# A change to a kernel

A Trainium2 kernel in Tile. Each change is traced through the code before it is run; then its result is given, and at the end why.

## The inputs

From the reference program:

~~~python
D_MODEL = 1024
BATCH = 1
SEQ = 256
DEPTH = 2
GRID_W = 64
CTX_LEN = 256
N_EVEN = (DEPTH + 1) // 2
N_ODD = DEPTH // 2
HEAD_DIM = 64
BLK = 128
A_HEADS = 4
A_DIM = 128
A_WIDTH = A_HEADS * A_DIM
A_CHUNK = 64
B_HEADS = 8
B_KV = 2
B_WIN = 128
C_HEADS = 8
C_KV = 2
D_HEADS = 8
NA_ROWS = 8
NA_COLS = 16
MIX_WIDTH = A_WIDTH + B_HEADS * HEAD_DIM
D_FF = 2816
ROPE_THETA = 10000.0
EPS = 1e-6
NEG = -1e30
EVEN_SPLITS = (A_WIDTH, A_WIDTH, A_WIDTH, A_WIDTH, 4 * A_HEADS, B_HEADS * HEAD_DIM, B_KV * HEAD_DIM, B_KV * HEAD_DIM)
ODD_SPLITS = (C_HEADS * HEAD_DIM, C_KV * HEAD_DIM, C_KV * HEAD_DIM, D_HEADS * HEAD_DIM, D_HEADS * HEAD_DIM, D_HEADS * HEAD_DIM)
EVEN_COLS = sum(EVEN_SPLITS)
ODD_COLS = sum(ODD_SPLITS)
f32 = jnp.float32
PLE_DIM = 256
BLOCK = 128
N_MIXERS = 3
LN_EPS = 1e-5
DEEPNORM_ALPHA = (2 * DEPTH) ** 0.25
DEEPNORM_BETA = (8 * DEPTH) ** -0.25
A_GROUPS = ((128, 1), (512, 4), (2048, 16))
A_HEADS_2 = D_MODEL // HEAD_DIM
B_KV_HEADS = 2
C_N_SEL = 16
def setup_inputs(seed=0):
    out = dict(first_inputs(seed))
    for name, value in second_inputs(seed + 1).items():
        if name != "x":
            out[name + "_2"] = value
    return out
def setup_inputs(seed=0):
    import zlib
    import numpy as np
    out = dict(_drawn_inputs(seed))
    spreads = {}
    factors = {'ada_b': 2.951,
     'norm_g': 8.0,
     'ffn_conv_b': 8.0,
     'mlstm_head_g': 8.0,
     'swa_qk_g': 8.0,
     'swa_sink': 8.0,
     'gqa_qk_g': 8.0,
     'na_qk_g': 8.0,
     'na_rpb': 8.0,
     'b_sinks_2': 8.0}
    for name, (base, spread) in spreads.items():
        noise = np.random.default_rng([zlib.crc32(name.encode()), seed]).standard_normal(out[name].shape)
        drawn = base * np.exp(spread * noise) if base else spread * noise
        out[name] = jnp.asarray(drawn.astype(out[name].dtype))
    for name, factor in factors.items():
        out[name] = (out[name] * factor).astype(out[name].dtype)
    return out
~~~

## The kernel

This version passes the check below. Parts that the changes do not touch are left out, as marked.

~~~python
from contextlib import ExitStack
import numpy as np
import concourse.bacc as _bacc
import concourse.bass as bass
import concourse.tile as _tile
from concourse import mybir
from concourse._compat import with_exitstack
F32 = mybir.dt.float32
F32R = mybir.dt.float32r
BF16 = mybir.dt.bfloat16
AF = mybir.ActivationFunctionType
ALU = mybir.AluOpType
# ... lines 13 to 22 left out
FPARTS = ((0, 4), (4, 4), (8, 4), (12, 4), (16, 4), (20, 2))
C_ADAB = 0
C_NG = C_ADAB + 96
C_CW = C_NG + 32
C_CB = C_CW + 264
# ... lines 28 to 46 left out
T_PS = 2688
T_NC = 2816
T_NS = 2944
T_NAM = 3072
T_RF = 3136
T_RB = 3648
T_MF = 4160
T_MB = 4672
T_SW1 = 5184
T_SW2 = 5312
# ... lines 57 to 62 stand in the diff
    i = np.arange(128)
    t[:, T_ID:T_ID + 128] = np.eye(128)
    t[:, T_J:T_J + 128] = np.eye(128)[::-1]
    t[:, T_TRIF:T_TRIF + 512] = np.tile(np.where(i[:, None] <= i[None, :], 0, NEG), (1, 4))
    t[:, T_TRIB:T_TRIB + 512] = np.tile(np.where(i[:, None] >= i[None, :], 0, NEG), (1, 4))
    tok = np.arange(256)
    f32 = np.float32
    freq = f32(10000.0) ** (-np.arange(0, 32, 2, dtype=f32) / f32(32))
    ar = (tok // 64).astype(f32)[:, None] * freq[None]
    ac = (tok % 64).astype(f32)[:, None] * freq[None]
    ang = np.concatenate([ar, ar, ac, ac], -1)
# ... lines 74 to 84 left out
    for b in range(2):
        s = slice(128 * b, 128 * b + 128)
        m = np.concatenate([g0[s], g1[s][:, s], g2[s][:, s]], -1)
# ... lines 88 to 90 left out
    cn = np.concatenate([np.cos(an), np.cos(an)], -1)
    sn = np.concatenate([-np.sin(an), np.sin(an)], -1)
# ... lines 93 to 113 left out
def _plan():
    p = []
    def cols(name, c0, cn=256, k0=0, kn=8, kind="g", at=0):
        p.append((kind, name, k0, kn, c0, cn, at))
    def ada(l, j, c):
        cols(("ada_w", l), 1024 * j + 256 * c, kind=("a", l, j, c))
    def adas(l, js):
        return [(l, j, c) for j in js for c in range(4)]
# ... lines 122 to 134 left out
    def ffn(l):
        for i, fp in enumerate(FPARTS):
            up(l, *fp)
            if i:
                down(l, *FPARTS[i - 1])
        down(l, *FPARTS[-1])
    def spread(extra, start, tail=0, skip=0):
        q = list(extra)
        body = p[start:]
        del p[start:]
        for i, x in enumerate(body):
            p.append(x)
            if i >= skip and len(q) > tail:
                ada(*q.pop(0))
        while q:
            ada(*q.pop(0))
# ... lines 151 to 158 left out
    n = len(p)
    for c0 in (2576, 2064, 2320, 0, 256, 1024, 1280):
        cols(e, c0, at=0 if c0 < 1024 else W_N)
    spread(adas(0, (2, 4)), n)
    n = len(p)
    cols(e, 1536)
    cols(e, 1792)
    wout(0, 1)
    wout(0, 0)
# ... lines 168 to 186 stand in the diff
            for s in range(3):
                cols(a, 3072 * g + 1024 * s + 256 * hg, at=W_N)
        cols(a, 9216 + 256 * hg, at=W_T)
    for half in range(2):
        for n in range(2):
            cols(("a_w_out_2", 0), 512 * n, 512, 4 * half, 4, at=W_T)
    cols(("ple_w_proj_2", 0), 0, 1024, 0, 2, at=W_T)
    for n in range(4):
        cols(("ple_w_gate_2", 0), 256 * n, at=W_T)
    b = ("b_w_in_2", 0)
    cols(b, 1024, at=W_N)
# ... lines 198 to 205 left out
        cols(("ple_w_gate_2", 1), 256 * n, at=W_T)
    return p
def _subs(kn, cn):
    if kn == 8:
        return [(4 * i, 4, 0, cn) for i in range(2)]
    return [(0, kn, cn // 2 * i, cn // 2) for i in range(2)]
class _Pipe:
    def __init__(self):
        self.pending, self.live = [], []
# ... lines 215 to 220 stand in the diff
        for d in self.later:
            d[0] -= cost
        while self.later and self.later[0][0] <= 0:
            self.later.pop(0)[1]()
    def flush(self):
        while self.later:
            self.later.pop(0)[1]()
    def add(self, stages, early=False):
        if not self.pending and not self.live:
            self.credit = 0.0
        self.pending.append((early, stages))
    def slot(self):
        for u in list(self.live):
            u.pop(0)()
            if not u:
                self.live.remove(u)
        if self.pending:
            early, u = self.pending.pop(0)
            if not early:
                self.flush()
# ... lines 241 to 246 stand in the diff
        if self.credit >= self.pace:
            self.credit = min(self.credit - self.pace, self.pace)
            self.slot()
    def settle(self, pending, total):
        while len(self.pending) > pending or len(self.pending) + len(self.live) > total:
            self.slot()
    def drain(self):
        self.settle(0, 0)
class _Rows:
    def __init__(self, pool):
        self.pool = pool
    def tile(self, shape, dt=F32, **kw):
        es = 2 if dt is BF16 else 4
        n = int(np.prod(shape[1:]))
        t = self.pool.tile([128, -(-n * es // 512) * 512 // es], dt, **kw)
        v = t[0:shape[0], 0:n]
        if len(shape) == 3:
            v = v.rearrange("p (a b) -> p a b", a=shape[1])
        elif len(shape) == 4:
            v = v.rearrange("p (a b c) -> p a b c", a=shape[1], b=shape[2])
        elif len(shape) == 5:
            v = v.rearrange("p (a b c d) -> p a b c d", a=shape[1], b=shape[2], c=shape[3])
        return v
class _K:
    def __init__(self, ctx, tc, aps, out, stop=None, dbg=None):
        self.ctx, self.tc, self.nc = ctx, tc, tc.nc
        self.aps, self.out = aps, out
# ... lines 274 to 276 left out
        pool = lambda n, b, **kw: ctx.enter_context(tc.tile_pool(name=n, bufs=b, **kw))
# ... lines 278 to 281 left out
        self.raw_p = rows("raw", 2)
        self.wp = rows("whl", 4)
        self.wx = None
        self.pool_lo = 0
# ... lines 286 to 288 left out
        self.pipe = _Pipe()
# ... lines 290 to 300 left out
    def nm(self, s):
        self.n += 1
        return f"{s}_{self.n}"
    def psum(self, tag, shape, bufs=None):
        kw = {} if bufs is None else {"bufs": bufs}
        n = int(np.prod(shape[1:]))
        t = self.ps.tile([128, 512], F32, tag=tag, name=self.nm(tag), **kw)
# ... lines 308 to 324 left out
    def e(self, *shape):
        n = int(np.prod(shape))
        v = self.tm.tile([128, 512], F32, tag="e", name=self.nm("e"))[:, 0:n]
        if len(shape) == 2:
            v = v.rearrange("p (a b) -> p a b", a=shape[0])
        elif len(shape) == 3:
            v = v.rearrange("p (a b c) -> p a b c", a=shape[0], b=shape[1])
        elif len(shape) == 4:
            v = v.rearrange("p (a b c d) -> p a b c d", a=shape[0], b=shape[1], c=shape[2])
        return v
    def ptile(self, tag):
        return self.ap.tile([128, 512], F32, tag=tag, name=self.nm(tag))
    def small(self, shape, tag):
        return self.sm.tile(list(shape), F32, tag=tag, name=self.nm(tag))
    def wraw(self):
        t = self.raw_p.tile([128, 2048], F32, tag="raw", name=self.nm("raw"))
        self.nc.sync.dma_start(t, self.aps["w"][self.wi])
        self.wi += 1
        return t
    def split(self, raw, kn, cn, at=0):
# ... lines 345 to 347 left out
        hi = p.tile([128, 1152], F32R, tag="hi", name=self.nm("whi"))[:, at:at + 1024]
        lo = p.tile([128, 1152], F32R, tag="lo", name=self.nm("wlo"))[:, at:at + 1024]
        nc.scalar.copy(hi, raw)
        if self.pool_lo and self.ws % self.pool_lo == 0:
            nc.gpsimd.tensor_tensor(lo, raw, hi.bitcast(F32), op=ALU.subtract)
        else:
            nc.vector.tensor_sub(lo, raw, hi.bitcast(F32))
        return tuple(t.rearrange("p (k c) -> p k c", k=kn) for t in (hi, lo))
    def prefetch(self, n):
        while len(self.ready) < n and self.wi < len(self.plan):
            kind, name, k0, kn, c0, cn, at = self.plan[self.wi]
            raw = self.wraw()
            if kind != "g":
                self.ready.append((kind, raw.rearrange("p (k c) -> p k c", k=kn)))
                continue
            W = []
            for x, (a, ka, b, cb) in enumerate(_subs(kn, cn)):
                W.append(self.split(raw[:, 1024 * x:1024 * x + 1024], ka, cb, at) + (a, ka, b, cb))
            self.ready.append((kind, W))
    def w(self):
        while True:
            self.prefetch(1)
            kind, W = self.ready.pop(0)
# ... lines 371 to 374 left out
    def flush_ada(self):
        while True:
            self.prefetch(1)
            if not self.ready or self.ready[0][0] == "g":
                self.pipe.flush()
                return
            kind, W = self.ready.pop(0)
# ... lines 382 to 391 left out
    def gemm_t(self, W, X, n, evac, k0=0, parts=None, hooks=()):
        sl = lambda m: slice(128 * m, 128 * m + 128)
        parts = parts or [(0, n)]
        if W[0][2] != W[1][2]:
            ms = W[0][5] // 128
            accs = [self.pg(128, n) for _ in range(ms)]
            for i, (a, b) in enumerate(parts):
                Xp = [t[:, :, a:b] for t in X]
                for x in range(2):
                    for m in range(ms):
                        self.mm_t(accs[m][:, a:b], W[x], sl(m), Xp, k0, x == 0, x == 1)
                        self.pipe.advance(3 * W[x][3] * (b - a))
                        if x and i == len(parts) - 1:
                            evac(m, accs[m])
                        self.pipe.tick(3 * W[x][3] * (b - a))
        else:
            hooks = list(hooks)
            for i, (a, b) in enumerate(parts):
                Xp = [t[:, :, a:b] for t in X]
                for x in range(2):
                    for m in range(W[x][5] // 128):
                        acc = self.pg(128, n)
                        self.mm_t(acc[:, a:b], W[x], sl(m), Xp, k0, True, True)
                        self.pipe.advance(3 * W[x][3] * (b - a))
# ... lines 416 to 419 left out
                        if hooks and i == len(parts) - 1:
                            hooks.pop(0)()
                        self.pipe.tick(3 * W[x][3] * (b - a))
            for h in hooks:
                h()
    def gemm_n(self, W, X, tb, out):
        nc = self.nc
        s = slice(tb * 128, tb * 128 + 128)
# ... lines 428 to 434 left out
        self.pipe.advance(24 * out.shape[-1])
        self.pipe.tick(24 * out.shape[-1])
    def constants(self):
        nc, cst = self.nc, self.cst
        a = self.aps
# ... lines 440 to 443 left out
        self.cols = cst.tile([128, C_N], F32, name="cols")
# ... lines 445 to 449 left out
        nc.scalar.activation(th, ct, AF.Tanh, scale=0.5)
        nc.vector.tensor_scalar(th, th, 0.5, 0.5, op0=ALU.mult, op1=ALU.add)
# ... lines 452 to 459 left out
        self.side = dict(l0=(0, 0, 1, 0), l1=(0, 0, 1, 0), a=(0, 0, 1, 0), b=(0, 0, 0, 0))
        self.to_act, self.rope_pool, self.lo_pool, self.norm_pool = self.side["l0"]
        self.H = [cst.tile([128, KD, 512], F32R, name=f"H{i}") for i in range(2)]
        self.rows = cst.tile([128, R_N], F32, name="rows")
        self.mod = [cst.tile([128, 6, 2, 8], F32, name=f"mod{l}") for l in range(2)]
# ... lines 465 to 472 left out
    def ada(self, kind, raw, now=False):
        nc = self.nc
        _, l, j, c = kind
        acc = self.po(128, 256) if now else self.pg(128, 256)
        for k in range(KD):
            g = 32 * (k % 4)
            nc.tensor.matmul(acc[g:g + 32], self.sc[:, k, :], raw[:, k], start=(k < 4), stop=(k >= 4))
        self.pipe.tick(2048)
# ... lines 481 to 485 left out
        def fin():
# ... lines 487 to 490 left out
            nc.vector.tensor_reduce(red, tp.rearrange("p q (g m) -> p q m g", g=4)[:, :, 0:2, :], axis=AX.X, op=ALU.add)
            o = self.mod[l][:, j, :, 2 * c:2 * c + 2].rearrange("p t q -> p q t")
            a0 = C_ADAB + 48 * l + 8 * j + 2 * c
            nc.vector.tensor_tensor(o, red, self.cols[:, a0:a0 + 2].unsqueeze(2).to_broadcast([128, 2, 2]), op=ALU.add)
            if j in (1, 4):
                g = C_NG + 16 * l + 8 * (j // 3) + 2 * c
                nc.vector.scalar_tensor_tensor(o, o, 1.0, self.cols[:, g:g + 2].unsqueeze(2).to_broadcast([128, 2, 2]),
                                               op0=ALU.add, op1=ALU.mult)
        if now:
# ... lines 500 to 505 stand in the diff
        acc, n, k = st
        sq = acc if k == 0 else self.e(n)
        if square:
            self.nc.scalar.activation(sq, src, AF.Square)
        elif k == 0:
            self.nc.vector.tensor_copy(sq, src)
        else:
            sq = src
        if k:
# ... lines 515 to 554 left out
    def modulate(self, l, w, segs, H, bc, h0=0, ks=range(KD)):
# ... lines 556 to 558 left out
        for k in ks:
# ... lines 560 to 562 left out
            for a, b, t in segs:
                sl = slice(a - t0, b - t0)
                A = self.mod[l][:, 3 * w + 1, t, k:k + 1]
                B = self.mod[l][:, 3 * w, t, k:k + 1]
                nc.scalar.activation(H[0][:, k, h0 + a - t0:h0 + b - t0], xr[:, sl], AF.Identity, bias=B, scale=A)
                nc.gpsimd.tensor_scalar(fu[:, sl], xr[:, sl], A, B, op0=ALU.mult, op1=ALU.add)
            nc.vector.tensor_sub(H[1][:, k, h0:h0 + n], fu, H[0][:, k, h0:h0 + n].bitcast(F32))
    def hilo(self, hi, lo, src, scale=None, pool=False):
        nc = self.nc
        if scale is None:
# ... lines 573 to 577 left out
        else:
            nc.scalar.activation(hi, src, AF.Copy if isinstance(scale, float) else AF.Identity, scale=scale)
            nc.vector.scalar_tensor_tensor(lo, src, scale, hi.bitcast(F32), op0=ALU.mult, op1=ALU.subtract)
    def dump(self, name, src, parts=None):
        if name in self.dbg:
            for sl, src in parts or [(slice(None), src)]:
                self.nc.sync.dma_start(self.dbg[name][:, sl], src)
def _mlstm_gates(K, hp, pool, dp, g):
    nc = K.nc
    gb = K.cols[:, C_GB:C_GB + 1]
    ws = [K.ptile("P") for _ in range(3)] + [K.ptile("PT") for _ in range(3)]
# ... lines 589 to 591 left out
    rst = [K.e(512) for _ in range(2)]
# ... lines 593 to 595 left out
    nc.vector.scalar_tensor_tensor(e1, f, -1.0, f, op0=ALU.mult, op1=ALU.max)
    nc.scalar.activation(e1, e1, AF.Exp, scale=-1.0)
    nc.scalar.activation(e1, e1, AF.Ln, bias=1.0)
    nc.vector.scalar_tensor_tensor(lf, f, 0.0, e1, op0=ALU.min, op1=ALU.subtract)
    for x, (of, ob) in enumerate(((T_RF, T_RB), (T_MF, T_MB))):
        nc.sync.dma_start(rst[x][0:32], K.tab_d[0:32, of:of + 512])
        nc.sync.dma_start(rst[x][32:36], K.tab_d[32:36, ob:ob + 512])
    a, b = slice(0, 32), slice(32, 36)
    nc.vector.tensor_tensor_scan(F[a], rst[0][a], lf[a], 0.0, ALU.mult, ALU.add)
    nc.vector.tensor_tensor_scan(F[b, ::-1], rst[0][b, ::-1], lf[b, ::-1], 0.0, ALU.mult, ALU.add)
# ... lines 606 to 621 left out
    nc.scalar.activation(fl, fl, AF.Exp, scale=-1.0)
# ... lines 623 to 634 left out
    cols = pool.tile([128, 14, 36], F32, name="mcols")
# ... lines 636 to 643 left out
    K.pipe.defer(40000, turn)
# ... lines 645 to 647 left out
class _Head:
    def __init__(self, K, pool, h, st, qT, kT, vN, tri):
        self.K, self.pool, self.h, self.st = K, pool, h, st
        self.qT, self.kT, self.vN, self.tri = qT, kT, vN, tri
        self.W, self.offs = [], []
    def rows(self):
        K = self.K
        self.m = []
        for d in range(2):
            r = self.h + 32 * d
            m = self.pool.tile([128, 512], F32, tag="mrow", name=K.nm("mrow"), bufs=4)
            K.nc.scalar.dma_start(m, self.st["Md"][r:r + 1, :].to_broadcast([128, 512]))
            self.m.append(m)
    def weights(self):
        K, nc, st = self.K, self.K.nc, self.st
        v = lambda t: t.rearrange("p (b s) -> p b s", b=4)
        for d in range(2):
# ... lines 665 to 668 left out
            pos = {blk: p for p, blk in enumerate(st["order"][d])}
            Wt = self.pool.tile([128, 1280], F32, tag="wt", name=K.nm("wt"), bufs=4)
            off = {}
            n = 0
            for i in range(4):
                for j in range(4):
# ... lines 675 to 678 left out
                    src, sg = (md, 1.0) if i == j else (m, -1.0)
                    nc.scalar.activation(Wt[:, n:n + 128], src[:, 128 * j:128 * j + 128], AF.Exp,
                                         bias=st["cols"][:, c, r:r + 1], scale=sg)
                    n += 128
            self.W.append(Wt)
            self.offs.append(off)
    def scores(self, i):
        K, nc, h = self.K, self.K.nc, self.h
# ... lines 687 to 689 left out
        for d in range(2):
            runs = []
            for j in range(4):
# ... lines 693 to 696 left out
                else:
                    runs.append([j, j + 1])
# ... lines 699 to 702 left out
    def out(self, j):
        K, nc, h, st = self.K, self.K.nc, self.h, self.st
        if j == 0:
            self.hn = self.pool.tile([128, 4, 128], F32, tag="hn", name=K.nm("hn"), bufs=2)
# ... lines 707 to 709 left out
        for d in range(2):
            iis = [i for i in range(4) if (i, j) in self.offs[d]]
            for x, i in enumerate(iis):
# ... lines 713 to 716 left out
        nc.vector.scalar_tensor_tensor(dn, o[:, :, 128], -1.0, st["cols"][:, 10 + j, h:h + 33:32], op0=ALU.mult,
# ... lines 718 to 721 left out
        nc.scalar.activation(hn[:, j], o[:, 0, 0:128], AF.Identity, scale=rc[:, 0:1])
        nc.vector.scalar_tensor_tensor(hn[:, j], o[:, 1, 0:128], rc[:, 1:2], hn[:, j], op0=ALU.mult, op1=ALU.add)
        junk = self.pool.tile([128, 128], F32, tag="junk", name=K.nm("junk"), bufs=2)
        nc.scalar.activation(junk, hn[:, j], AF.Square, accum_out=self.ssq[:, j:j + 1])
    def norm(self):
        K, nc = self.K, self.K.nc
        ms = K.small([128, 4], "hms")
        nc.vector.tensor_scalar(ms, self.ssq, 1.0 / 128.0, EPS, op0=ALU.mult, op1=ALU.add)
# ... lines 730 to 732 left out
    def turn(self, ta):
        K, nc, h = self.K, self.K.nc, self.h
# ... lines 735 to 737 left out
        nc.vector.scalar_tensor_tensor(self.qT[:, h], ta[:, h], 1.0, hT, op0=ALU.add, op1=ALU.mult)
def _heads(K, hd, gate, mixb, mul, segs):
    nc = K.nc
    def step(acc, W, s, X, k, first, last):
        hi, lo = W[0:2]
        nc.tensor.matmul(acc, hi[:, k % 4, s], X[0][:, k], start=first, stop=False)
        nc.tensor.matmul(acc, hi[:, k % 4, s], X[1][:, k], start=False, stop=False)
        nc.tensor.matmul(acc, lo[:, k % 4, s], X[0][:, k], start=False, stop=last)
        K.pipe.advance(1536)
    def filler():
        for c in range(2):
            W = K.w()
# ... lines 750 to 756 left out
        for c in range(2):
            W = K.w()
# ... lines 759 to 772 left out
        for _ in range(n):
# ... lines 774 to 810 left out
def _score(K, out, q, k, stop=True):
    K.nc.tensor.matmul(out, q[0], k[0], start=True, stop=False)
    K.nc.tensor.matmul(out, q[1], k[1], start=False, stop=stop)
def _rms8(K, ps, n, mul=None):
# ... lines 815 to 842 left out
def _attn_pair(K, nk, q, k, vv, ocol, post=None, scale=None, nscale=None, nsink=None, sink=None, masks=None, bias=None,
               idm=None, ident=None, early=False):
# ... lines 845 to 899 left out
def _unit(K, probs, kb, vv, ocol, ident, post, early=False):
# ... lines 901 to 918 left out
                u["T"].append(K.ptile("PT")[:, 0:128 * kb].rearrange("p (b q) -> p b q", b=kb))
# ... lines 920 to 923 left out
                    nc.vector.tensor_copy(u["T"][e], tp)
# ... lines 925 to 930 left out
                nc.tensor.matmul(o[64 * e:64 * e + 64], vv(e, b), u["T"][e][:, b], start=(b == 0), stop=(b == kb - 1))
# ... lines 932 to 936 left out
        self.K, self.shape, self.t = K, shape, None
# ... lines 938 to 941 left out
def _begin(K, H, segs, kT):
    nc, tc = K.nc, K.tc
    main = K.raw_p
    with tc.tile_pool(name="raw0", bufs=5, reuse_waits="tile") as rp:
        rp = _Rows(rp)
        def load():
            kind = K.plan[K.wi][0]
            K.raw_p = rp
            raw = K.wraw()
            K.raw_p = main
            return kind, raw.rearrange("p (k c) -> p k c", k=KD)
        A = [load(), load()]
        raw = [K.wraw()]
        gr = main.tile([128, 2048], F32, tag="raw", name="agw")[:, 0:1024]
        nc.sync.dma_start(gr, K.aps["agw"])
        A += [load() for _ in range(3)]
        bc = rp.tile([128, 512], F32, tag="bc0", name="bc0", bufs=1)
        K.rstd(segs, bc)
        W = {}
        def split(i, x):
            W[i, x] = K.split(raw[i][:, 1024 * x:1024 * x + 1024], 4, 256)
        split(0, 0), split(0, 1)
        gw = [rp.tile([128, 1024], F32R, tag=f"gw{i}", name=f"gw{i}", bufs=1) for i in range(2)]
        K.hilo(gw[0], gw[1], gr)
        gw = [t.rearrange("p (k c) -> p k c", k=KD) for t in gw]
        acc = [K.pg(128, 512) for _ in range(3)] + [K.pscore(128, 512)]
# ... lines 968 to 972 left out
        for c in range(5):
            if c < 4:
                for _ in range(2):
                    K.ada(*A.pop(0), True)
                if c == 0:
                    A.append(load())
                    raw.append(K.wraw())
                if c < 2:
                    A.append(load())
                K.modulate(0, 0, segs, H, bc, 0, (2 * c, 2 * c + 1))
                if c == 1:
                    split(1, 0)
# ... lines 985 to 987 left out
            for x in range(2):
                for m in range(2):
                    hi, lo = W[(c - 1) // 2, x]
                    s = slice(128 * m, 128 * m + 128)
                    for k in ks:
                        mm(acc[2 * x + m], hi[:, k % 4, s], lo[:, k % 4, s], k)
                if c == 2 and x == 0:
                    split(1, 1)
# ... lines 996 to 999 left out
        for m in range(4):
            nc.scalar.activation(kT[:, m], acc[m], AF.Copy, scale=128.0 ** -0.5)
    return ga
def _layer0(K):
    nc, tc = K.nc, K.tc
    cols, rows = K.cols, K.rows
    segs = ((0, 256, 1), (256, 512, 0))
    with tc.tile_pool(name="h0", bufs=1, reuse_waits="tile") as hp, ExitStack() as es:
        hp = _Rows(hp)
        H = K.H
        pool = _Rows(es.enter_context(tc.tile_pool(name="l0", bufs=1, reuse_waits="tile")))
        dp = es.enter_context(tc.tile_pool(name="md", bufs=1, space=bass.MemoryType.DRAM))
        kT = pool.tile([128, 4, 512], F32R, tag="kT", name="kT").bitcast(F32)
        ga = _begin(K, H, segs, kT)
        nc.sync.dma_start(rows, K.aps["rows"].partition_broadcast(128))
# ... lines 1015 to 1019 left out
        with tc.tile_pool(name="att0", bufs=4, reuse_waits="tile") as ap, tc.tile_pool(name="swa", bufs=1, reuse_waits="tile") as sp:
# ... lines 1021 to 1030 left out
            nc.vector.tensor_scalar(nsink, rows[:, R_SINK:R_SINK + 8], -1.0, None, op0=ALU.mult)
            def swa(q, pr, t, o):
                kvh = pr // 2
                h2 = slice(2 * pr, 2 * pr + 2)
# ... lines 1035 to 1038 left out
                _attn_pair(K, nk, [[q["T"][e][:, pr, 128 * t:128 * t + 128]] * 2 for e in range(2)],
# ... lines 1040 to 1048 left out
            K.pipe.pace = 7000
# ... lines 1050 to 1060 left out
            W = K.w()
            values(0, W, 0)
            values(0, W, 1)
            K.pipe.drain()
        with tc.tile_pool(name="mls", bufs=1, reuse_waits="tile") as mp:
# ... lines 1066 to 1073 left out
            nc.vector.tensor_scalar(hg2, cols[:, C_HG:C_HG + 4], 0.5, None, op0=ALU.mult)
# ... lines 1075 to 1079 left out
            W = K.w()
# ... lines 1081 to 1088 left out
            if K.stop == "mix0":
                for x in range(2):
                    K.dump("mix0" + "l" * x, None, [(slice(0, 4), mixa[x].bitcast(F32)),
                                                    (slice(4, 8), mixb[x].bitcast(F32))])
# ... lines 1093 to 1100 left out
def _ple_proj(K, pool, l):
# ... lines 1102 to 1104 left out
    nc.sync.dma_start(pr, K.aps["p"][l])
# ... lines 1106 to 1108 left out
    K.gemm_t(K.w(), (ph, pl), 256, lambda m, g: nc.scalar.activation(pp[:, m], g, AF.Copy, scale=0.5))
    return pp
def _wout(K, l, mix, segs, k0=0, parts=None, st=None, hooks=()):
    nc = K.nc
    t0 = segs[0][0]
    def evac(m, g, lo=0, hi=512):
        for a, b, t in segs:
# ... lines 1116 to 1118 left out
            nc.vector.scalar_tensor_tensor(x, g[:, a - t0:b - t0], K.mod[l][:, 2, t, m:m + 1], x, op0=ALU.mult,
# ... lines 1120 to 1125 left out
def _ffn(K, l, segs, st, nxt=None):
    nc, tc, cols = K.nc, K.tc, K.cols
    t0, n = segs[0][0], segs[-1][1] - segs[0][0]
    ns = n // 256
    with tc.tile_pool(name=f"f{l}", bufs=1, reuse_waits="tile") as pool, tc.tile_pool(name=f"fw{l}", bufs=3, reuse_waits="tile") as wx:
        pool, wx = _Rows(pool), _Rows(wx)
        H = [h[:, :, t0:t0 + n] for h in K.H]
        split = len(segs) > 1
# ... lines 1134 to 1137 left out
        cb = cols[:, C_CB + 44 * l:C_CB + 44 * l + 44]
        nc.vector.tensor_scalar(hw[:, 0:3], cw[:, :, 22:44], 0.5, None, op0=ALU.mult)
        nc.vector.tensor_scalar(hw[:, 3], cb[:, 22:44], 0.5, None, op0=ALU.mult)
        def conv(g, w0, w1, w2, b):
            y = K.e(n)
            nc.scalar.activation(y, g, AF.Identity, bias=b, scale=w1)
            yv = y.rearrange("p (s t) -> p s t", s=ns)
            gv = g.rearrange("p (s t) -> p s t", s=ns)
            nc.vector.scalar_tensor_tensor(yv[:, :, 1:], gv[:, :, :-1], w0, yv[:, :, 1:], op0=ALU.mult, op1=ALU.add)
            nc.vector.scalar_tensor_tensor(yv[:, :, :-1], gv[:, :, 1:], w2, yv[:, :, :-1], op0=ALU.mult, op1=ALU.add)
            return y
        parts = {}
        K.wx = wx
        def glu(f, Gh, Gl, fi, gate, val):
            th = K.e(n)
            nc.scalar.activation(th, gate, AF.Tanh, scale=0.5)
            nc.vector.scalar_tensor_tensor(gate, th, 1.0, gate, op0=ALU.add, op1=ALU.mult)
            nc.vector.tensor_mul(val, gate, val)
            K.hilo(Gh[:, fi], Gl[:, fi], val)
        def up(i):
            f0, fn = FPARTS[i]
            G = pool.tile([128, 2, 4, n], F32R, tag="G", name=K.nm("G"), bufs=2)
            parts[i] = (G[:, 0], G[:, 1])
            for s in range(fn // 2):
                gates = {}
                def eg(m, g):
                    f = f0 + 2 * s + m
                    gates[m] = conv(g, cw[:, 0, f:f + 1], cw[:, 1, f:f + 1], cw[:, 2, f:f + 1], cb[:, f:f + 1])
# ... lines 1166 to 1169 left out
                first = ((256, 512), (0, 256)) if split and i == 0 and s == 0 else None
                K.gemm_t(K.w(), H, n, eg, 0, first)
                K.gemm_t(K.w(), H, n, ev)
        def down(i, st=None):
            fn = FPARTS[i][1]
            def evac(m, g, lo=0, hi=512):
                for a, b, t in segs:
                    if a - t0 < lo or b - t0 > hi:
                        continue
                    x = K.xt[:, m, a:b]
                    nc.vector.scalar_tensor_tensor(x, g[:, a - t0:b - t0], K.mod[l][:, 5, t, m:m + 1], x,
                                                   op0=ALU.mult, op1=ALU.add)
                    if st:
                        K.stat_add(st[t], x)
            cuts = ((256, 512), (0, 256)) if split and fn < 4 else None
            for c in range(2 if fn == 4 else 1):
# ... lines 1186 to 1195 stand in the diff
        down(len(FPARTS) - 1, nst)
        K.lookahead = 1
        K.wx = None
        K.flush_ada()
    K.dump(f"x{l}", K.xt)
    return nst
def _kv_gqa(K, pool, W, H, g, cs, sn, order):
    nc = K.nc
    C, S = _gain_tables(K, pool, g, cs, sn, K.nm("kg"))
    v = pool.tile([128, 4, 128], F32, name=K.nm("v"))
    kt = pool.tile([128, 2048], F32R, tag="kT2", name=K.nm("kT2"))
    kT = [kt[:, 1024 * i:1024 * i + 1024].rearrange("p (h k) -> p h k", h=2) for i in range(2)]
    rk = pool.tile([128, 2, 4], F32, name=K.nm("rk"))
    for t in order:
# ... lines 1210 to 1233 left out
        def turn(t, out):
# ... lines 1235 to 1238 left out
            sl = slice(256 * t, 256 * t + 256)
            K.hilo(kT[0][:, :, sl], kT[1][:, :, sl], tp.rearrange("p h b q -> p h (b q)"))
        K.pipe.defer(14000, lambda t=t, out=out: turn(t, out))
    return dict(kT=kT, v=v)
def _q_gqa(K, pool, H, g, cs, sn, tbs, half=None):
    nc = K.nc
    C, S = _gain_tables(K, pool, g, cs, sn, K.nm("qg"))
    r = pool.tile([128, 4, 8], F32, name=K.nm("qr"))
    nr = pool.tile([128, 4, 8], F32, name=K.nm("qnr"))
    nt = 128 * (tbs[-1] + 2 - tbs[0])
    T = [pool.tile([128, 4, nt], F32R, name=K.nm("qT2")) for _ in range(2)]
    q = dict(T=T, r=r, nr=nr)
    for c in range(2):
        W = K.w()
        for t0 in tbs:
# ... lines 1254 to 1259 left out
            hs = slice(4 * c, 4 * c + 4)
# ... lines 1261 to 1263 left out
            nc.gpsimd.tensor_scalar(nr[:, t0:t0 + 2, hs], rv, -1.0, 0.0, op0=ALU.mult, op1=ALU.add)
# ... lines 1265 to 1277 left out
            K.pipe.defer(14000, lambda d=[x[:, 2 * c:2 * c + 2, o:o + 256] for x in T], q=qe: _tpose_stack(
# ... lines 1279 to 1281 left out
def _layer1(K, st):
# ... lines 1283 to 1285 left out
    K.pool_lo = K.plo["l1"]
    K.to_act, K.rope_pool, K.lo_pool, K.norm_pool = K.side["l1"]
    with tc.tile_pool(name="l1", bufs=1, reuse_waits="tile") as pool, \
            tc.tile_pool(name="att1", bufs=3, reuse_waits="tile") as ap:
        pool, ap = _Rows(pool), _Rows(ap)
        K.ap = ap
# ... lines 1292 to 1298 left out
        rp = K.aps["rpb"]
        def load_bias(t):
            nb = pool.tile([128, 2048], F32R, tag="nab" if t == 0 else "kT2", name=K.nm("nab")).bitcast(F32)
# ... lines 1302 to 1313 left out
        def gqa(q, pr, t, o):
            kvh = pr // 2
            h2 = slice(2 * pr, 2 * pr + 2)
            _attn_pair(K, 512, [[q["T"][e][:, pr, 128 * t:128 * t + 128]] * 2 for e in range(2)],
# ... lines 1318 to 1321 left out
        def gqa_out(pr, o):
            K.hilo(mix[0][:, pr], mix[1][:, pr], o)
            if pr == 3:
                nb.append(load_bias(1))
# ... lines 1326 to 1330 left out
        K.pipe.pace = 12000
# ... lines 1332 to 1336 left out
        def na(pr, t):
            o = _Out(K, 128, 1, 128)
            sl = slice(128 - 128 * t, 256 - 128 * t)
# ... lines 1340 to 1344 left out
        for kind, c in ((0, 0), (2, 0), (1, 0), (0, 1), (2, 1), (1, 1)):
            W = K.w()
            for t in ((0, 1) if kind < 2 else (1,)):
# ... lines 1348 to 1359 left out
                if kind == 0:
# ... lines 1361 to 1364 left out
                    K.pipe.defer(14000, lambda d=[y[:, 2 * c:2 * c + 2, 256 * t:256 * t + 256] for y in kT], x=x:
# ... lines 1366 to 1368 left out
                def wr(o, hs):
                    for z in range(2):
                        nc.vector.tensor_tensor(o[:, :, :, z], p4[:, :, hs],
                                                r4[:, :, hs].unsqueeze(3).to_broadcast([128, 2, 2, 64]),
                                                op=ALU.mult)
                _stack_k(K, [y[:, 4 * c:4 * c + 4] for y in qT], wr, J)
            if kind == 1:
# ... lines 1376 to 1378 left out
                K.pipe.pace = 9000
        K.pipe.settle(8, 8)
        K.pipe.pace = 4000
        _wout(K, 1, mix, lat)
        K.pipe.drain()
# ... lines 1384 to 1389 left out
    K.pool_lo = K.plo["f1"]
    _ffn(K, 1, lat, st)
def _stack_k(K, dst, write, perm=None):
# ... lines 1393 to 1400 left out
    for y in range(2):
        x = K.e(2, 2, 2, 64)
        write(x, slice(2 * y, 2 * y + 2))
        K.pipe.defer(14000, lambda y=y, x=x: turn(y, x))
def _wout_ln(K, mix, y, pool, n):
    nc = K.nc
    mean = K.cmean[:, 0:1].to_broadcast([128, 128])
    acc = [K.stat(256) for _ in range(2)]
    cb = pool.tile([128, 256], F32, name=f"lnc{n}")
# ... lines 1410 to 1412 left out
    def shift():
# ... lines 1414 to 1416 left out
        nc.scalar.activation(cb, bc, AF.Copy, scale=4.0)
        for k in (4, 5, 6, 7, 0, 1):
            nc.vector.tensor_sub(y[:, k], y[:, k], cb)
        add(0)
        add(1)
    def evac(m, g):
        nc.vector.tensor_add(y[:, m], y[:, m], g)
        if m == 1:
            K.pipe.defer(2000, shift)
        if m == 3:
            K.pipe.flush()
        if m in (2, 3):
            pre.append(m)
# ... lines 1430 to 1455 left out
    nc, cols = K.nc, K.cols
# ... lines 1457 to 1466 left out
        nc.scalar.activation(th, g, AF.Tanh, scale=0.5)
# ... lines 1468 to 1471 left out
def _rope2(K, ps, C, S, parts=False):
# ... lines 1473 to 1493 left out
        nc.vector.tensor_scalar(q, t, scale, None, op0=ALU.mult)
# ... lines 1495 to 1509 left out
def _silu2(K, W, H, dst):
    nc = K.nc
    def evac(m, g):
        th = K.e(256)
        nc.scalar.activation(th, g, AF.Tanh, scale=0.5)
        nc.vector.scalar_tensor_tensor(dst[:, m], th, 1.0, g, op0=ALU.add, op1=ALU.mult)
# ... lines 1516 to 1519 left out
    K.hilo(hi, lo, y, pool=K.lo_pool)
def _wout2(K, mix, x, half):
    nc = K.nc
    def evac(m, g):
        if half == 0:
            nc.vector.scalar_tensor_tensor(x[:, m], x[:, m], ALPHA, g, op0=ALU.mult, op1=ALU.add)
# ... lines 1526 to 1529 left out
def _block2a(K):
    nc, tc = K.nc, K.tc
    K.pool_lo = K.plo["a"]
    K.to_act, K.rope_pool, K.lo_pool, K.norm_pool = K.side["a"]
    with tc.tile_pool(name="a2", bufs=1, reuse_waits="tile") as pool, tc.tile_pool(name="aw", bufs=2, reuse_waits="tile") as wx, ExitStack() as es:
        pool, wx = _Rows(pool), _Rows(wx)
        K.wx = wx
        qp = _Rows(es.enter_context(tc.tile_pool(name="a2q", bufs=2, reuse_waits="tile")))
        K.ap = _Rows(es.enter_context(tc.tile_pool(name="att2", bufs=3, reuse_waits="tile")))
        xp = pool.tile([128, KD, 256], F32, name="xp")
        H = [h[:, :, 0:256] for h in K.H]
        for k in range(KD):
            src = K.xt[:, k, 256:512].rearrange("p (c b a) -> p a b c", a=4, b=4)
            nc.gpsimd.tensor_scalar(xp[:, k].rearrange("p (a b c) -> p a b c", a=4, b=4), src, 1.0, 0.0,
                                    op0=ALU.mult, op1=ALU.add)
            K.hilo(H[0][:, k], H[1][:, k], xp[:, k])
        (cq, ck), (sq, sk) = _tables2(K, qp, T_PC, T_PS, -0.125, "pt")
        mk = K.table(T_MA, 1024, qp, "mka", bufs=1).rearrange("p (b n) -> p b n", b=2)
        zs = pool.tile([128, KD, 256], F32, name="zsa")
        mx = [h[:, :, 256:512] for h in K.H]
        def gemms(hg):
            qT = [qp.tile([128, 2, 256], F32, tag=f"qTa{i}", name=K.nm("qTa"), bufs=1) for i in range(2)]
            kT = [qp.tile([128, 2, 256], F32, tag=f"kTa{i}", name=K.nm("kTa"), bufs=1) for i in range(2)]
            qS = [qp.tile([128, 2, 256], F32R, tag=f"qS{i}", name=K.nm("qS")) for i in range(2)]
            kS = [qp.tile([128, 4, 256], F32R, tag=f"kS{i}", name=K.nm("kS")) for i in range(2)]
            v = [qp.tile([128, 2, 256], F32, tag=f"va{i}", name=K.nm("va"), bufs=1 if i else 2) for i in range(3)]
            for g in range(3):
                for s in range(3):
                    if g == 1:
                        K.pipe.settle(0, 0 if s == 2 else 4)
                    W = K.w()
# ... lines 1561 to 1563 left out
                    if s == 2:
                        nc.scalar.activation(v[g], ps, AF.Copy, scale=0.5)
                    else:
                        q, q2 = _rope2(K, ps, cq if s == 0 else ck, sq if s == 0 else sk, g == 0 and s == 1)
                        if g:
                            K.pipe.defer(14000, lambda d=(qT if s == 0 else kT)[g - 1], q=q: _tpose4(K, d, q))
# ... lines 1570 to 1574 left out
                        else:
                            K.pipe.defer(14000, lambda q=q: _tpose_stack(K, qS, q))
            _silu2(K, K.w(), H, zs[:, 2 * hg:2 * hg + 2])
            return qT, kT, qS, kS, v
        def unit(hg, pr, t, o, qT, kT, qS, kS, v):
            ts = slice(128 * t, 128 * t + 128)
            def probs():
                P = [K.ptile("P") for _ in range(2)]
# ... lines 1583 to 1585 left out
                for e in range(2):
                    S = K.pscore(128, 512)
                    r = slice(64 * e, 64 * e + 64)
# ... lines 1589 to 1594 left out
                    nc.scalar.activation(P[e], Sm, AF.Exp, bias=nb[:, e:e + 1], scale=-1.0,
# ... lines 1596 to 1610 left out
        K.pipe.pace = 10000
# ... lines 1612 to 1614 left out
        K.pipe.drain()
        es.close()
        K.wx = None
        pool2 = _Rows(es.enter_context(tc.tile_pool(name="a2b", bufs=1, reuse_waits="tile")))
# ... lines 1619 to 1624 left out
def _block2b(K):
    nc, tc, rows = K.nc, K.tc, K.rows
    K.pool_lo = K.plo["b"]
    K.to_act, K.rope_pool, K.lo_pool, K.norm_pool = K.side["b"]
    with tc.tile_pool(name="b2", bufs=1, reuse_waits="tile") as pool, tc.tile_pool(name="b2q", bufs=2, reuse_waits="tile") as qp, \
            tc.tile_pool(name="att3", bufs=4, reuse_waits="tile") as ap, tc.tile_pool(name="bw", bufs=2, reuse_waits="tile") as wx:
        pool, qp, ap, wx = _Rows(pool), _Rows(qp), _Rows(ap), _Rows(wx)
        K.ap = ap
        K.wx = wx
# ... lines 1634 to 1643 left out
        nc.vector.tensor_scalar(nsink, rows[:, R_BSINK:R_BSINK + 16], -1.0, None, op0=ALU.mult)
        zs = pool.tile([128, KD, 256], F32, name="zsb")
        mx = [h[:, :, 0:256] for h in K.H]
        W = K.w()
# ... lines 1648 to 1651 left out
        nc.scalar.activation(v, ps[:, :, 128:256], AF.Copy, scale=0.5)
# ... lines 1653 to 1669 left out
        def gemms(hg):
            K.pipe.settle(4, 4)
            ps = K.pg(128, 2, 256)
            W = K.w()
            for b in range(2):
                K.gemm_n(W, H, b, ps[:, b])
            q, _ = _rope2(K, ps, cq, sq)
            qT = [qp.tile([128, 2, 256], F32R, tag=f"qTb{i}", name=K.nm("qTb")) for i in range(2)]
            K.pipe.defer(14000, lambda: _tpose_stack(K, qT, q))
            _silu2(K, K.w(), H, zs[:, 2 * hg:2 * hg + 2])
            return qT
        def unit(hg, pr, t, o, qT):
            kt = 2 * hg + pr
            kvh = kt // 4
            h2 = slice(2 * kt, 2 * kt + 2)
# ... lines 1685 to 1692 left out
        K.pipe.pace = 5000
        K.lag = 1
# ... lines 1695 to 1701 left out
        K.pipe.drain()
# ... lines 1703 to 1709 left out
def kernel_body(ctx: ExitStack, tc: _tile.TileContext, aps, out, stop=None, dbg=None):
    K = _K(ctx, tc, aps, out, stop, dbg)
# ... lines 1712 to 1718 left out
def _colmaj(v):
    return np.ascontiguousarray(np.asarray(v).reshape(-1, 128).T)
def _layout(i):
    i = {k: np.asarray(v) for k, v in i.items()}
    out = {}
    kt = lambda a: np.ascontiguousarray(a.reshape(-1, 128, a.shape[-1]).transpose(1, 0, 2))
    x = np.concatenate([i["ctx"][0], i["x"][0]], 0)
    out["xt"] = kt(np.ascontiguousarray(x.T))
    out["ct"] = kt(np.stack([i["c"][0], i["c_ctx"]], -1))
    gb = i["mlstm_gate_b"][0].reshape(4, 4)
# ... lines 1729 to 1735 left out
    out["cols"] = np.ascontiguousarray(np.concatenate(
        [_colmaj(i[n]) for n in ("ada_b", "norm_g", "ffn_conv_w", "ffn_conv_b", "mlstm_head_g", "ln_g_2", "ln_b_2")]
        + [g], 1))
    out["rows"] = np.concatenate([i[n].reshape(-1) for n in ("swa_qk_g", "gqa_qk_g", "na_qk_g", "swa_sink",
                                                             "b_sinks_2")])
    out["rpb"] = np.ascontiguousarray(i["na_rpb"].reshape(-1))
    p = i["p_2"][:, 0]
    p = np.stack([p[0][PERM], p[1]])
    out["p"] = np.stack([kt(np.ascontiguousarray(p[l].T)) for l in range(2)])
    plan = _plan()
    w = np.empty((len(plan), 128, 2048), np.float32)
    for n, (kind, (name, l), k0, kn, c0, cn, _) in enumerate(plan):
        for x, (a, ka, b, cb) in enumerate(_subs(kn, cn)):
            src = i[name][l][128 * (k0 + a):128 * (k0 + a + ka), c0 + b:c0 + b + cb]
# ... lines 1750 to 1755 stand in the diff
    arrays = {f"in_{k}_dram": v for k, v in _layout(inputs).items()}
    nc = _bacc.Bacc("TRN2", target_bir_lowering=False, num_devices=1, dynamic_dma_scratch_size=1024)
    aps = {
        k[3:-5]: nc.dram_tensor(k, v.shape, mybir.dt.from_np(v.dtype), kind="ExternalInput").ap()
        for k, v in arrays.items()
    }
    out = nc.dram_tensor("out_0_dram", (128, KD, 256), F32, kind="ExternalOutput").ap()
    with _tile.TileContext(nc) as tc:
        kernel_body(tc, aps, out)
    r = _run(nc, [arrays], core_ids=[0])
    got = np.asarray(r.results[0]["out_0_dram"])
    return np.ascontiguousarray(got.transpose(1, 0, 2).reshape(D, 256).T)[None]
~~~

## The check

Each version is built for the chip and then run in the instruction-level simulator with its race detector on. The run must end, and the outputs must be finite and agree with the reference within bounds. A version can fail by a data race, a semaphore race, a deadlock, NaN or inf, wrong values, a read of memory that it has not written, or a refusal by the build. The simulator fills memory that was never written with NaN and refuses most reads of bytes that still belong to an earlier tile. Tile gives a tile its slot at its first write; tiles of one tag take their slots in the order in which the code first writes them, while other ready work may be reordered; a deadlock over slots is found when the kernel is built.

## Change 1, to the kernel above

~~~diff
--- before.py
+++ after.py
@@ -57,6 +57,8 @@
 T_MB0 = 5440
 T_MB1 = 5568
 T_N = 5824
+VECTOR = [(1, j, c) for j in (1, 0, 2, 4, 3, 5) for c in range(4)]
+VPACE = 8600
 PERM = [16 * c + 4 * b + a for a in range(4) for b in range(4) for c in range(16)]
 def _tables():
     t = np.zeros((128, T_N), np.float32)
@@ -168,19 +170,15 @@
     a3, a5 = adas(0, (3,)), adas(0, (5,))
     spread(a3 + a5[:2], n, 1)
     n = len(p)
-    late = adas(1, (2, 4, 3, 5))
     ffn(0)
-    spread(a5[2:] + adas(1, (1, 0)) + late[:9], n, 1)
+    spread(a5[2:], n)
     o = ("odd_w_in", 0)
     n = len(p)
     for c0 in (512, 0, 256, 1280, 768, 1792, 1536, 1024, 2048):
         cols(o, c0, at=W_N)
     wout(1, 0)
     wout(1, 1)
-    spread(late[9:16 - 1], n, 1, 3)
-    n = len(p)
     ffn(1)
-    spread(late[16 - 1:], n)
     a = ("a_w_in_2", 0)
     for hg in range(4):
         for g in range(3):
@@ -215,6 +213,7 @@
         self.pace = 1e9
         self.credit = 0.0
         self.later = []
+        self.side = None
     def defer(self, cost, fn):
         self.later.append([cost, fn])
     def advance(self, cost):
@@ -241,6 +240,8 @@
             u.pop(0)()
             self.live.append(u)
     def tick(self, cost):
+        if self.side:
+            self.side(cost)
         if not self.pending and not self.live:
             return
         self.credit += cost
@@ -500,6 +501,46 @@
             fin()
         else:
             self.pipe.defer(6000, fin)
+    def vector_ada(self, pool):
+        nc = self.nc
+        cb = pool.tile([128, 2, 1024], F32, name="cb")
+        nc.sync.dma_start(cb.rearrange("p t k -> p (t k)"), self.aps["cb"].partition_broadcast(128))
+        jobs = [(l, j, 2 * c + q, n, q) for n, (l, j, c) in enumerate(VECTOR) for q in range(2)]
+        def fetch(i):
+            t = pool.tile([128, 1024], F32, tag="ar", name=self.nm("ar"), bufs=3)
+            nc.sync.dma_start(t, self.aps["v"][jobs[i][3]][:, 1024 * jobs[i][4]:1024 * jobs[i][4] + 1024])
+            return t
+        tiles = [fetch(0), fetch(1)]
+        yield
+        for t in range(2):
+            for s in (slice(0, 512), slice(512, 1024)):
+                sg = self.e(512)
+                nc.scalar.activation(sg, cb[:, t, s], AF.Tanh, scale=0.5)
+                nc.vector.tensor_scalar(sg, sg, 0.5, 0.5, op0=ALU.mult, op1=ALU.add)
+                nc.vector.tensor_mul(cb[:, t, s], cb[:, t, s], sg)
+            yield
+        for i, (l, j, m, _, _) in enumerate(jobs):
+            raw = tiles.pop(0)
+            if i + 2 < len(jobs):
+                tiles.append(fetch(i + 2))
+            a0 = C_ADAB + 48 * l + 8 * j + m
+            out = self.mod[l][:, j, :, m:m + 1]
+            for t in range(2):
+                prod = raw if t else pool.tile([128, 1024], F32, tag="prod", name=self.nm("prod"), bufs=1)
+                nc.vector.tensor_tensor_reduce(prod, raw, cb[:, t], 1.0, self.cols[:, a0:a0 + 1], ALU.mult, ALU.add,
+                                               out[:, t])
+                if t and j in (1, 4):
+                    g = C_NG + 16 * l + 8 * (j // 3) + m
+                    nc.vector.tensor_scalar(out, out, 1.0, self.cols[:, g:g + 1], op0=ALU.add, op1=ALU.mult)
+                yield
+    def side_step(self, steps):
+        state = [0.0]
+        def step(cost):
+            state[0] += cost
+            if state[0] >= VPACE:
+                state[0] -= VPACE
+                next(steps, None)
+        return step
     def stat(self, n):
         return [self.sa.tile([128, n], F32, tag=f"st{n}", name=self.nm("st")), n, 0]
     def stat_add(self, st, src, square=True):
@@ -1186,10 +1227,20 @@
                 K.gemm_t(K.w(), parts[i], n, lambda m, g, *r: evac(4 * c + m, g, *r), 0, cuts,
                          K.norm(st[0], l + 1, 0, segs[1], 256, 3) if st else ())
         K.wide = True
+        steps = None
+        if split:
+            steps = K.vector_ada(pool)
+            next(steps)
+            K.pipe.side = K.side_step(steps)
         for i in range(len(FPARTS)):
+            if split:
+                K.pool_lo = int(0 < i < len(FPARTS) - 1)
             up(i)
             if i:
                 down(i - 1)
+        K.pipe.side = None
+        for _ in steps or ():
+            pass
         K.lookahead = 0
         K.wide = False
         nst = nxt(segs) if nxt else None
@@ -1750,6 +1801,9 @@
             w[n, :, 1024 * x:1024 * x + 1024] = src.reshape(ka, 128, cb).transpose(1, 0, 2).reshape(128, 1024)
     out["w"] = w
     out["tab"] = _tables()
+    out["cb"] = np.concatenate([i["c"][0], i["c_ctx"]])
+    out["v"] = np.stack([i["ada_w"][l][:, 1024 * j + 256 * c:1024 * j + 256 * c + 256].T.reshape(2, 128, 1024)
+                         .transpose(1, 0, 2).reshape(128, 2048) for l, j, c in VECTOR])
     return out
 def kernel(**inputs):
     from concourse.bass_utils import run_bass_kernel_spmd as _run
~~~

### Trace

1. The hunks, in order.
 - Constants: `VECTOR` has 24 triples for layer 1, and `VPACE = 8600`.
 - `_plan`: all layer 1 `ada` entries go, and `spread(a5[2:], n)` remains in ffn(0).
 - `_Pipe`: a `side` field, called at the head of `tick`.
 - `_K.vector_ada`: pool tile `cb` [128,2,1024], tag `ar` with 3 bufs, tag `prod` with 1 buf, and four `e` tiles. It writes `mod[1]`. `side_step` paces it.
 - `_ffn`: for `split` it starts the generator, sets `pool_lo`, and empties the generator after the loop.
 - `_layout`: new inputs `cb` and `v`.

2. Is every removed `ada` replaced? Before, layer 1 had `adas(1, (1, 0))`, 8 entries, and `late`, 4×4 = 16. It was spread as `late[:9]`, `late[9:15]`, `late[15:]`, for 24 in all. `VECTOR` covers j in (1,0,2,4,3,5) with c 0..3, also 24. With q in 0,1 there are 48 jobs, and m = 2c+q covers 0..7 for each j. `mod[1]` [128,6,2,8] is fully written.

3. Layer 0's remainder: `a5[2:]` has c = 2 and 3. They stand after body items 0 and 1 of ffn(0), where they stood before, as they led the old list. `fin` is deferred by 6000, and each `up` unit advances 3·4·512 = 6144. They therefore finish ahead of `down(0)`, which follows eight `up` pieces.

4. Does losing an `ada` at a plan boundary let a prefetch put a "g" piece into a closing pool? ffn(0) formerly ended with one tail `ada`; now the next piece is an `odd_w_in` "g". `K.lookahead = 0` is set before `down(len(FPARTS) - 1, nst)`, and `K.wx = None` is set before `K.flush_ada()`. The old ffn(1) used `spread(late[16 - 1:], n)` with tail 0, so its single entry stood after item 0 and its end already met a "g" directly. That is the same function over the same boundary shape. `flush_ada` finds "g", flushes and returns. At layer 1's end `wx` is None, so a prefetched ffn(1) piece uses `self.wp`, which outlives both. The selection lines 345-347 are left out, and this reading of them follows the `wx` assignments.

5. Host layout of `v`. `ada_w[l][:, 256 cols].T` is (256,1024), reshaped to (2,128,1024) = [q,p,k], then transposed to [p,q,k] and flattened to 2048. The slice `1024*q : 1024*q+1024` gives, on partition p, weight column 1024j+256c+128q+p over k = 0..1023. That is column tile m = 2c+q. The bias `C_ADAB + 48*l + 8*j + m` matches `_colmaj`: 6144/128 = 48 columns a layer, 8 a j. First job: l=1, j=1, m=0, column 56. Middle job 24 is j=4, c=0, q=0, column 80. Last job 47 is j=5, m=7, column 95, just below `C_NG` = 96.

6. Order of the two conditionings: `cb` is c then c_ctx, so t = 0 is c. `ct` stacks `c` first as well, and `segs` gives the context part t = 1. Both agree. `c_ctx` must be 1-D of 1024, since `np.stack` with `i["c"][0]` already needs it. The SiLU is `cb * (0.5*tanh(cb/2)+0.5)`, the formula used for `th`. Its four half passes run before the first job, and the same generator yields only afterwards.

7. Product and reduction: with t = 0, `prod` takes raw·cb and `out[:, 0]` takes the sum. With t = 1, `prod = raw` overwrites raw in place, after its other reader at t = 0. The reduction is seeded with the bias column [128,1] in the scalar place. No read of raw follows. For j in (1,4), `(out + 1.0) * g` over both t runs only at t = 1, when both values exist. This equals `fin`'s add then `(o+1)*g`. `C_NG + 16*l + 8*(j//3) + m` gives 112 at job 0, as in `fin`. Is the positional order (scale, seed, op0, op1, accumulator) the builder's? No printed line uses this instruction elsewhere, so it stays open. Operands themselves are fp32 in SBUF on VectorE; the Trainium skill's page "VectorE: DVE Perf Modes" permits a [P, 1] scalar operand read per partition.

8. The accumulator lands in `out[:, t]`, and the next VectorE instruction may read it. The same page warns that DRAIN does not make such a read safe without a semaphore. These accesses are ordinary tile operands, whose read-after-write Tile tracks and waits for. The block is outside `tile_critical`.

9. Slots of `ar`: `fetch(0)` and `fetch(1)` take slots 0 and 1. Job 0 fetches 2 into slot 2. Job 1 fetches 3 into slot 0, and job 0's two reductions are already traced before it. Middle job 24 fetches 26 over 23's slot, equally finished. Jobs 46 and 47 fetch nothing, and two tiles remain to pop. A sync-queue DMA waiting on job i-1 waits on VectorE work that stands earlier, so the weight DMAs behind it are not part of a cycle. `prod` with one buffer is rewritten once a job by the same engine and has no reader.

10. `e` tiles: four `sg` tiles, two in each of two steps, are called from `tick`. At that point at most the two `gates` tiles and a finished conv are held. Each `sg` is dead after its `tensor_mul`. In `ffn`, two gates, the value conv and `th` already coexist, four tiles; two gates plus one `sg` is three. No holder waits for a later `sg`, so no slot cycle forms.

11. Names: `K.side` is a dict, while the new field is `pipe.side`, on another object. The method is `side_step`. In `_ffn` the local `cb` is a cols slice, separate from the tile name. `aps["cb"]` and `aps["v"]` come from `in_cb_dram` and `in_v_dram` through `k[3:-5]`. `partition_broadcast(128)` gives [128,2048], matching `p (t k)`. Slot tags without `tag` cannot come from `_Rows.tile`'s variable `t`, or `v` and `rk` in `_kv_gqa` would share one slot. `name` separates them.

12. When is `mod[1]` first read? `nxt(segs)` and the norm hooks under `down(..., nst)` both stand after `for _ in steps or ()`, which exhausts the generator. `pipe.side` is None by then. For layer 1 `steps` is None, and `() ` is iterated. Earlier `down(i - 1)` has `st=None`, so its hooks are empty.

13. `pool_lo`: 0 for i = 0, 1 for i = 1..4, 0 for i = 5. With 1, `ws % 1 == 0` sends each low part to `gpsimd.tensor_tensor`, with SBUF operands only. At 0 the guard avoids a modulo by zero. `_layer1` resets it. GpSimd never touches PSUM here.

14. Space: growth is 8 + 12 + 4 = 24 KiB in `f0`. Known residents there: G 2×16 = 32, fw 3×9 = 27, H 32, raw 16, whl 4×9 = 36, and xt 16 if [128,8,512] fp32. With 24 that makes 183 KiB, plus `e` tiles, rows and small pools whose counts are left out. Active space is 224 KiB. The total cannot be formed but about 40 KiB is left for those. No PSUM is added.

15. Weighing: data layout, biases, readiness of `mod[1]`, slot order and plan boundaries all close. The riskiest new access is the seeded `tensor_tensor_reduce` into `out[:, t]`, ordered before use by the exhausting loop ahead of `nxt`. What remains is its unseen signature and the unformed space total, the latter of which would be a build refusal. The forecast is a pass.

Verdict before the run: it passes the check (chance of passing: 78 in 100).

### Result

The version passed the check.

## Why change 1 passed

A near version read memory that it had not written, or went out of bounds:

~~~text
RuntimeError: Attempt to read data for sbuf tensor mod0_105 (id: 17) accessed memory that's uninitialized
~~~

From that version to this one:

~~~diff
--- before.py
+++ after.py
@@ -172,5 +172,5 @@
     n = len(p)
     ffn(0)
-    spread(a5[2:], n, 1)
+    spread(a5[2:], n)
     o = ("odd_w_in", 0)
     n = len(p)
~~~

Layer 0's last two modulation pieces, `a5[2:]` (j = 5, c = 2 and 3), must reach `_ffn` before its first `down`, which multiplies by `K.mod[l][:, 5, t, m:m + 1]`. In `spread`, an entry is placed after a body item only while `len(q) > tail`; anything left is appended after the whole body.

The old list ended in layer 1 pieces, so `tail` 1 held back one of those. With layer 1 gone, `spread(a5[2:], n, 1)` holds back c = 3 of layer 0 itself. `fin` writes columns `2 * c:2 * c + 2`, so m = 6 and 7 stay unwritten until after the last `down`, while `down(0)` reads them in its second piece. The message names `mod0`, which fits exactly. That this multiply is the reading instruction is likely, as the message does not name it.

`spread(a5[2:], n)` has `tail` 0. Both pieces follow items 0 and 1, their deferred `fin` runs among the remaining `up` pieces, and eight `up` pieces precede `down(0)`.

The deciding rule comes from the code of `spread`, and the message confirms it: a value must be traced as written before its reader. Tile can order accesses, but cannot supply a write that comes later in the program. Layer 1's modulation is safe because `for _ in steps or ()` empties the generator before `nxt(segs)`.

On a chip. No chip run of this version is shown, and a pass in the simulator leaves that open.

The trace in hindsight. The forecast was right. Step 3 decided it: it placed `a5[2:]` after items 0 and 1, ahead of `down(0)`, though it did not say what `tail` 1 would do. One clause there is false: "each `up` unit advances 3·4·512 = 6144". The first gemm is cut in two parts, so each of its calls advances 3·4·256 = 3072; both layer 0 pieces come after it, so nothing changes. Step 6 is also wrong that the generator "yields only afterwards": it yields once after the first fetches and once after each `t` of the SiLU, three times before the first job. The four half passes still come before every reduction in the generator's own order, so the conclusion stands.

Step 4 rested on the left-out pool choice in `split`, step 10 on left-out lines of the value evacuation and an unseen `e` count, and step 11 on a guess about default tags. The pass settles the open signature of `tensor_tensor_reduce` and the unformed space total as far as build and simulator go.

To carry over. When a list passed to a helper that holds back its last entries is shortened, work out which entry is now held back and whether its consumer comes before the place where it is appended.
